# A change to a kernel

A Trainium2 kernel in raw Bass. Each change is traced through the code before it is run; then its result is given, and at the end why.

## The inputs

From the reference program:

~~~python
D_MODEL = 2048
BATCH = 1
SEQ = 256
DEPTH = 1
DEC_BATCH = 8
DEC_SEQ = 4
PAST_LEN = 2048
PAGE_SIZE = 128
D_MIX = D_MODEL
D_MLSTM = D_MIX // 2
N_HEADS = 4
HEAD_DIM = D_MLSTM // N_HEADS
D_CONV = D_MIX - D_MLSTM
CONV_WIDTH = 31
D_FF = 5632
CHUNK = 64
EPS = 1e-6
FFN_RES = 0.5
D_IN = 4 * D_MLSTM + 2 * D_CONV + 2 * N_HEADS
kernel_name = "hymba_mlstm_conformerconv_macaron_step"
_drawn_inputs = setup_inputs
def setup_inputs(seed: int = 0) -> dict:
    key = jax.random.key(seed)
    ks = iter(jax.random.split(key, 40))
    nrm = lambda shape, s: jax.random.normal(next(ks), shape, jnp.float32) * s
    gain = lambda shape: 1.0 + nrm(shape, 0.05)
    Lr = DEPTH
    b_f = jnp.broadcast_to(jnp.linspace(3.0, 6.0, N_HEADS, dtype=jnp.float32), (Lr, N_HEADS)) + nrm((Lr, N_HEADS), 0.01)
    return {
        "x_prompt": nrm((BATCH, SEQ, D_MODEL), 1.0),
        "x_sample": nrm((DEC_BATCH, DEC_SEQ, D_MODEL), 1.0),
        "state_mlstm_C": nrm((Lr, DEC_BATCH, N_HEADS, HEAD_DIM, HEAD_DIM), 0.1),
        "state_mlstm_n": nrm((Lr, DEC_BATCH, N_HEADS, HEAD_DIM), 0.1),
        "state_mlstm_m": nrm((Lr, DEC_BATCH, N_HEADS), 1.0),
        "state_conv": nrm((Lr, DEC_BATCH, CONV_WIDTH - 1, D_CONV), 0.5),
        "g_ffn1_pre": gain((Lr, D_MODEL)),
        "w_ffn1_gate": nrm((Lr, D_MODEL, D_FF), D_MODEL ** -0.5),
        "w_ffn1_up": nrm((Lr, D_MODEL, D_FF), D_MODEL ** -0.5),
        "w_ffn1_down": nrm((Lr, D_FF, D_MODEL), D_FF ** -0.5),
        "g_ffn1_post": gain((Lr, D_MODEL)),
        "g_mix_pre": gain((Lr, D_MODEL)),
        "w_in": nrm((Lr, D_MODEL, D_IN), D_MODEL ** -0.5),
        "b_igate": nrm((Lr, N_HEADS), 0.1),
        "b_fgate": b_f,
        "w_dw": nrm((Lr, CONV_WIDTH, D_CONV), CONV_WIDTH ** -0.5),
        "b_dw": nrm((Lr, D_CONV), 0.02),
        "g_conv_ln": gain((Lr, D_CONV)),
        "b_conv_ln": nrm((Lr, D_CONV), 0.02),
        "w_out": nrm((Lr, D_MIX, D_MODEL), D_MIX ** -0.5),
        "g_mix_post": gain((Lr, D_MODEL)),
        "g_ffn2_pre": gain((Lr, D_MODEL)),
        "w_ffn2_gate": nrm((Lr, D_MODEL, D_FF), D_MODEL ** -0.5),
        "w_ffn2_up": nrm((Lr, D_MODEL, D_FF), D_MODEL ** -0.5),
        "w_ffn2_down": nrm((Lr, D_FF, D_MODEL), D_FF ** -0.5),
        "g_ffn2_post": gain((Lr, D_MODEL)),
    }
def setup_inputs(seed=0):
    import zlib
    import numpy as np
    out = dict(_drawn_inputs(seed))
    spreads = {}
    factors = {'b_dw': 3.473, 'b_conv_ln': 7.614, 'g_ffn2_post': 3.455}
    for name, (base, spread) in spreads.items():
        noise = np.random.default_rng([zlib.crc32(name.encode()), seed]).standard_normal(out[name].shape)
        drawn = base * np.exp(spread * noise) if base else spread * noise
        out[name] = __import__('jax').numpy.asarray(drawn.astype(out[name].dtype))
    for name, factor in factors.items():
        out[name] = (out[name] * factor).astype(out[name].dtype)
    return out
~~~

## The kernel

This version passes the check below. Parts that the changes do not touch are left out, as marked.

~~~python
from contextlib import ExitStack
import concourse.bass as bass
import concourse.mybir as mybir
import numpy as np
F32 = mybir.dt.float32
F32R = mybir.dt.float32r
ALU = mybir.AluOpType
ACT = mybir.ActivationFunctionType
AX_X = mybir.AxisListType.X
P = 128
D_MODEL = 2048
D_FF = 5632
SEQ = 256
NB, NT = 8, 4
NS = NB * NT
TOK = SEQ + NS
H, DH = 4, 256
DC = DH // P
# ... lines 19 to 22 left out
EPS = 1e-6
XC = D_MODEL // P
CC = D_CONV // P
CH = 8
SLOTS = 4
PIECE = CH * P
FF_HALVES = (24, 20)
HEAD_TILES = 12
LOOK = 3
# ... lines 32 to 38 stand in the diff
FFN_PIECES = sum(UP_PIECES) + sum(DOWN_PIECES)
FFN_TILES = sum(2 * n + XC for n in FF_HALVES)
GATE_P, GATE_T = FFN_PIECES, FFN_TILES
HEAD_P, HEAD_T = GATE_P + XC // CH, GATE_T + 1
OUT_P, OUT_T = HEAD_P + H * HEAD_TILES * XC // CH, HEAD_T + H * HEAD_TILES
FFN2_P, FFN2_T = OUT_P + XC * XC // CH, OUT_T + XC
PIECES = FFN2_P + FFN_PIECES
# ... lines 46 to 51 left out
R_BM, R_EM, R_GK, R_WI, ROWS = 0, TOK, 2 * TOK, 3 * TOK, 3 * TOK + NS
# ... lines 53 to 61 left out
TAP_PAIRS = (4, 3, 3, 4)
TAPS_FROM = (13, 10, 10, 10)
LATE = (3, 0, 0, 3)
MIX_FROM = (FIRST - 1) * XC // CH
# ... lines 66 to 77 left out
TILE_KINDS = tile_kinds()
def tile_of(h, kind):
    return HEAD_T + TILE_KINDS.index((h, kind))
# ... lines 81 to 89 stand in the diff
class Chain:
    def __init__(self, eng, sem):
        self.eng, self.sem, self.base, self.k, self.i, self.per = eng, sem, 0, 0, None, 0
    def link(self, ins):
        ins.then_inc(self.sem, 1)
        self.k += 1
        self.eng.wait_ge(self.sem, at(self.base + self.k, self.per, self.i))
    def enter(self, i, per):
        self.base, self.k, self.i, self.per = self.base + self.k, 0, i, per
    def leave(self, times):
        assert self.k == self.per, (self.k, self.per)
        self.base, self.k, self.i, self.per = self.base + self.per * times, 0, None, 0
def hybrid_layer_kernel(nc, stream, x_in, vecs, gate_vec, c_in, n_in, conv_in,
                        y_out, cp_out, np_out, cs_out, ns_out, m_out, conv_out):
    with ExitStack() as ctx:
        def sb(name, shape, dt=F32):
            return ctx.enter_context(nc.sbuf_tensor(name, shape, dt))
        def sem(name):
            return ctx.enter_context(nc.semaphore(name))
# ... lines 109 to 113 left out
        vec = sb("vec", [P, VEC])
        ones = sb("ones", [P, P])
        ident = sb("ident", [P, P])
        rstd = sb("rstd", [P, TOK])
# ... lines 118 to 123 stand in the diff
        pad_bytes = -(-4 * PADT // 32) * 32
        def place(name, shape, dt=F32, where=None):
            t = nc.alloc_sbuf_tensor_at(name, shape, dt, offset=where if where is not None else arena[0])
            if where is None:
# ... lines 128 to 151 left out
        rows = place("rows", [H, ROWS])
# ... lines 153 to 183 left out
        rowc = ssq[0:H, :]
        ysum = rpost
# ... lines 186 to 192 stand in the diff
        hi_ready = sem("hi_ready")
        lo_ready = [sem(f"lo_ready{s}") for s in range(SLOTS)]
        piece_done = sem("piece_done")
        tile_evicted = sem("tile_evicted")
# ... lines 197 to 204 stand in the diff
        pads_ready, az_ready, e_ready, e1_ready, ln_ready = (sem("pads_ready"), sem("az_ready"), sem("e_ready"),
                                                             sem("e1_ready"), sem("ln_ready"))
# ... lines 207 to 223 left out
        c_landed, out_stored, small_stored = sem("c_landed"), sem("out_stored"), sem("small_stored")
# ... lines 225 to 233 left out
        def gain(name, c):
            k = GAINS.index(name) * XC + c
            return vec[:, k:k + 1]
# ... lines 237 to 253 left out
        def _(sp):
            sp.dma_start(vec[:, :], vecs).then_inc(vec_landed, 16)
            for what, n in (("w", 0), ("x", 0), ("w", 1), ("x", 1), ("w", 2), ("w", 3), ("x", 2), ("x", 3)):
                if what == "w":
                    sp.dma_start(raw[:, n, :], stream[n]).then_inc(landed[n], 16)
                else:
                    sp.dma_start(x[:, 4 * n:4 * n + 4, :], x_in[:, 4 * n:4 * n + 4, :]).then_inc(x_landed[n], 16)
            with sp.Fori(1, PIECES // SLOTS) as m:
                for s in range(SLOTS):
                    sp.wait_ge(lo_ready[s], m * 1)
                    sp.dma_start(raw[:, s, :], stream[m * SLOTS + s]).then_inc(landed[s], 16)
# ... lines 265 to 275 stand in the diff
            sp.wait_ge(cp_stored, 16 * H)
            sp.wait_ge(small_stored, 32)
        @block.tensor
        def _(pe):
            def tile_start(T, per, i):
                if i is None and T in SPARE_BANK:
                    return
                if i is not None or T >= 4:
                    pe.wait_ge(tile_evicted, at(T - 7 if i is None and T - 4 in SPARE_BANK else T - 3, per, i))
# ... lines 285 to 304 left out
            def project_first(T, g, x_from):
                for t in range(FIRST):
                    tile_start(T + t, 0, None)
                for f in range(FIRST * XC):
# ... lines 309 to 314 left out
                    last = multiply(T + t, g + n, j, k, xh, xl, k == 0, k == XC - 1)
                    if j == CH - 1:
                        last.then_inc(piece_done, 1)
# ... lines 318 to 325 stand in the diff
                    if k == 0:
                        tile_start(T + t, tper, i)
# ... lines 328 to 330 left out
                    last = multiply(T + t, g + f // CH, f % CH, k, hh, hl, k == 0, k == n_chunks - 1)
                    if f % CH == CH - 1:
                        last.then_inc(piece_done, 1)
            def ffn(g, T, h_from, x_from, sums):
                for half, n in enumerate(FF_HALVES):
# ... lines 336 to 344 stand in the diff
                        start = 2
                    with pe.Fori(start, n // 2) as i:
                        for q in range(4):
                            project(T + q, g + 2 * q, 4, 8, i)
                    T, g = T + 2 * n, g + UP_PIECES[half]
                    tiles = 4 if half == 0 else 8
                    with pe.Fori(0, XC // tiles) as i:
                        down(T, g, 0, tiles, n, tiles, tiles * n // CH, i, h_from)
                    T, g, h_from = T + XC, g + DOWN_PIECES[half], h_from + n
                return g, T
# ... lines 355 to 365 stand in the diff
                    pe.wait_ge(args_ready, 1)
                    pe.wait_ge(rows_ready, 4)
                    pe.wait_ge(tile_evicted, tile_of(0, "k0") + 1)
# ... lines 369 to 373 left out
                pe.matmul(bank[5][:, 0:half], pick, rows[:, 0:half], start=True, stop=True).then_inc(rowsT_done, 1)
# ... lines 375 to 485 left out
            def between(p, j):
                for h in range(H):
# ... lines 488 to 500 left out
                        attend(h)
# ... lines 502 to 510 stand in the diff
                    ln_squares()
            for p in range(MIX_FROM, MIX):
# ... lines 513 to 516 left out
                for j in range(CH):
                    k = p % 2 * CH + j
                    last = multiply(T, g, j, k, xh, xl, k == 0, k == XC - 1)
# ... lines 520 to 555 left out
            for q in range(4):
                for n in range(DC):
                    last = multiply(OUT_T + q, OUT_P + 7, DC * q + n, early + n, mh, ml, False, n == DC - 1)
# ... lines 559 to 561 left out
            def out_half(T, g, lo, i):
                piece_start(g, 8, i)
                for j in range(CH):
                    if lo:
                        last = multiply_conv(T, g, j, j, j == CH - 1)
                    else:
                        last = multiply(T, g, j, j, mh, ml, j == 0, False)
                last.then_inc(piece_done, 1)
            with pe.Fori(1, XC // 4) as i:
                for q in range(4):
                    tile_start(OUT_T + q, 4, i)
# ... lines 573 to 585 stand in the diff
                if g >= PIECES:
                    return
                act.wait_ge(landed[g % SLOTS], at(16 * (g // SLOTS + 1), 16 * per // SLOTS, i))
# ... lines 589 to 598 stand in the diff
                        if splits[p] == c:
                            split_hi(g + p)
                    if n_new is None:
                        act.wait_ge(x_landed[c // 4], 16)
                    else:
                        act.wait_ge(x_new, n_new + c + 1)
                    act.activation(xh[:, c, :], x[:, c, :], ACT.Copy, scale=gain(pre, c)).then_inc(x_hi, 1)
                    if n_new is not None or c % 2:
                        act.activation(y[:, c, :], x[:, c, :], ACT.Square).then_inc(xsq_ready, 1)
            def ffn(g, T, f_from, sq_from, norm_at):
                for half, n in enumerate(FF_HALVES):
                    def gate_up(i, T, f, k, before, after):
                        for p in before:
                            split_hi(p, 8, i)
                        act.wait_ge(tile_evicted, at(T + 1, 4, i))
                        if i is not None or f >= 1:
                            act.wait_ge(gated, at(f, 2, i))
                        act.activation(scr[:, 2, :], scr[:, f % 2, :], ACT.Sigmoid).then_inc(sig_ready, 1)
                        for p in after:
                            split_hi(p, 8, i)
                        act.wait_ge(h_f32, at(f + 1, 2, i))
                        act.activation(hh[:, k, :], scr[:, 4, :], ACT.Copy).then_inc(h_hi, 1)
# ... lines 621 to 627 stand in the diff
                        gate_up(None, T + 6, f_from + 3, 3, (g + 17,), (g + 18,))
                    with act.Fori(2 - 2 * half, n // 2) as i:
                        for jj in range(2):
                            g4 = g + 4 * jj
                            gate_up(i, T + 2 * jj, f_from + jj, i * 2 + jj, (g4 + 3, g4 + 4), (g4 + 5, g4 + 6))
                    T, g = T + 2 * n, g + UP_PIECES[half]
# ... lines 634 to 662 stand in the diff
            def gate_logs():
                act.wait_ge(az_ready, 1)
                act.activation(gt[:, 3, :], gt[:, 2, :], ACT.Exp, scale=-1.0).then_inc(e_ready, 1)
# ... lines 666 to 765 left out
            def ln_part(p):
# ... lines 767 to 783 left out
                if p in (97, 98):
                    n = p - 97
                    act.wait_ge(piece_done, OUT_P)
                    act.wait_ge(ln_silu, 4 * (n + 1))
                    act.activation(xh[:, 4 * n:4 * n + 4, :], yc[:, 4 * n:4 * n + 4, :], ACT.Copy).then_inc(ln_hi, 1)
# ... lines 789 to 795 stand in the diff
                    gate_rows()
# ... lines 797 to 802 left out
                for h in range(H):
                    conv_part(h, p - CONV_AT[h])
                    head_part(h, p - KEYS_AT[h])
# ... lines 806 to 850 stand in the diff
                                         in1=xh[:, c, :].bitcast(F32), op0=ALU.mult, op1=ALU.subtract)\
                   .then_inc(x_ready, 1)
            def x_operands(g, pre, n_x, splits):
                for c in range(XC):
                    for p in splits:
# ... lines 856 to 887 stand in the diff
                while n:
                    ins = dve.tensor_tensor(y[:, 0:n, :], y[:, 0:n, :], y[:, n:2 * n, :], ALU.add)
                    if n > 1:
                        link(ins)
                    else:
                        ins.then_inc(xsq_sum, 1)
                    n //= 2
            def evict_scaled(T, tper, i, out, k=None):
                src = bank[tile_bank(T)][:, 0:TOK]
                if k is None:
                    ins = dve.tensor_tensor(out, src, rstd[:, :], ALU.mult)
                else:
                    ins = dve.scalar_tensor_tensor(out=out, in0=src, scalar=k, in1=rstd[:, :], op0=ALU.mult,
# ... lines 901 to 903 left out
            def ffn(g, T, f_from, norm_at):
                for half, n in enumerate(FF_HALVES):
                    def gate_up(i, T, f, k, done, before, between):
                        for p in before:
                            split_lo(p, 8, i)
                        dve.wait_ge(piece_done, at(done[0], 8, i))
                        evict_scaled(T, 4, i, scr[:, f % 2, :])
                        for p in between:
                            split_lo(p, 8, i)
                        dve.wait_ge(piece_done, at(done[1], 8, i))
                        evict_scaled(T + 1, 4, i, scr[:, 3, :])
                        dve.wait_ge(gated, at(f + 1, 2, i))
                        dve.tensor_tensor(scr[:, 4, :], scr[:, 5 + f % 2, :], scr[:, 3, :], ALU.mult).then_inc(h_f32, 1)
                        dve.wait_ge(h_hi, at(f + 1, 2, i))
                        dve.tensor_tensor(hl[:, k, :], scr[:, 4, :], hh[:, k, :].bitcast(F32), ALU.subtract)\
# ... lines 919 to 926 stand in the diff
                        gate_up(None, T + 6, f_from + 3, 3, (g + 14, g + 16), (), (g + 18,))
                    with dve.Fori(2 - 2 * half, n // 2) as i:
                        for jj in range(2):
                            g4 = g + 4 * jj
                            gate_up(i, T + 2 * jj, f_from + jj, i * 2 + jj, (g4 + 2, g4 + 4), (g4 + 4,), (g4 + 6,))
                    T, g = T + 2 * n, g + UP_PIECES[half]
                    tiles = 4 if half == 0 else 8
                    per = tiles * n // CH
                    loops = XC // tiles
                    with dve.Fori(0, loops if g + per * loops < PIECES else loops - 1) as i:
                        down_body(g, T, tiles, n, per, i, half, 0)
                    if g + per * loops >= PIECES:
                        down_body(g + per * (loops - 1), T + tiles * (loops - 1), tiles, n, per, None, half,
                                  tiles * (loops - 1))
                    T, g, f_from = T + XC, g + DOWN_PIECES[half], f_from + n
            def down_body(g, T, tiles, n, per, i, half, d0):
                t = 0
                for p in range(per):
                    split_lo(g + p + LOOK, per, i)
                    if (p + 1) * CH >= (t + 1) * n:
                        dve.wait_ge(piece_done, at(g + p + 1, per, i))
                        out = y[:, at(d0 + t, tiles, i), :]
                        src = bank[(T + t) % 4][:, 0:TOK]
                        if half == 0:
                            ins = dve.tensor_copy(out, src)
                        else:
                            ins = dve.tensor_tensor(out, src, out, ALU.add)
                        ins.then_inc(tile_evicted, 1)
                        t += 1
            def evict(p):
# ... lines 957 to 965 left out
                elif kind[0] == "b":
                    if 2 * h + j:
                        dve.wait_ge(sigb_ready, 2 * h + j)
                    ins = dve.tensor_tensor(scr[:, 1, :], src, rstd[:, :], ALU.mult)
                elif kind[0] == "k":
                    ins = dve.scalar_tensor_tensor(out=qkvo[:, 1, j, :], in0=src, scalar=DH ** -0.5, in1=rstd[:, :],
                                                   op0=ALU.mult, op1=ALU.mult)
                elif kind[0] == "v":
                    ins = dve.tensor_tensor(qkvo[:, 2, j, :], src, rstd[:, :], ALU.mult)
                elif kind[0] == "q":
                    ins = dve.tensor_tensor(qkvo[:, 0, j, :], src, rstd[:, :], ALU.mult)
                else:
                    if 2 * h + j:
                        dve.wait_ge(osig_ready, 2 * h + j)
                    ins = dve.tensor_tensor(scr[:, 3, :], src, rstd[:, :], ALU.mult)
                ins.then_inc(tile_evicted, 1)
            dve.wait_ge(vec_landed, 16)
# ... lines 983 to 993 stand in the diff
            dve.tensor_tensor(g_in, gates[0:H, 0:TOK], rstd[0:H, :], ALU.mult)
            dve.tensor_tensor(g_f, gates[32:32 + H, 0:TOK], rstd[32:32 + H, :], ALU.mult).then_inc(tile_evicted, 1)
            dve.wait_ge(tile_evicted, GATE_T + 1)
# ... lines 997 to 1205 left out
            for t in range(4):
                if t < 3:
                    dve.wait_ge(out0_done, t + 1)
                else:
                    dve.wait_ge(piece_done, OUT_P + 8)
                out_evict(t, None)
            with dve.Fori(1, XC // 4) as i:
                for p in range(8):
                    split_lo(OUT_P + p + LOOK, 8, i)
# ... lines 1215 to 1232 stand in the diff
                                   ALU.subtract).then_inc(lo_ready[g % SLOTS], 1)
            def clear_ssq(k):
                if k:
# ... lines 1236 to 1258 stand in the diff
                        pool.wait_ge(sig_ready, at(f + 1, 2, i))
                        pool.tensor_tensor(scr[:, 5 + f % 2, :], scr[:, f % 2, :], scr[:, 2, :], ALU.mult)\
                            .then_inc(gated, 1)
                        split_lo(after, 8, i)
                    if half == 0:
                        gate_up(None, f_from, g + 11, g + 13)
                        gate_up(None, f_from + 1, g + 12, g + 14)
                        gate_up(None, f_from + 2, g + 15, g + 16)
                        gate_up(None, f_from + 3, g + 17, g + 18)
                    with pool.Fori(2 - 2 * half, n // 2) as i:
                        for jj in range(2):
                            gate_up(i, f_from + jj, g + 4 * jj + 3, g + 4 * jj + 5)
                    T, g = T + 2 * n, g + UP_PIECES[half]
                    tiles = 4 if half == 0 else 8
                    per = tiles * n // CH
# ... lines 1274 to 1291 stand in the diff
            pool.wait_ge(pool_chain, 1)
            pool.affine_select(out=ident[:, :], in_=ident[:, :], compare_op=ALU.not_equal, fill=1.0, base=0,
                               pattern=[[-1, P]], channel_multiplier=1).then_inc(consts_ready, 1)
            for c in range(XC):
                for p in START_SPLITS:
                    if START_SPLITS[p] == c:
                        split_lo(p)
                if c % 2 == 0:
                    pool.wait_ge(x_landed[c // 4], 16)
# ... lines 1301 to 1307 stand in the diff
            pool.memset(lfm[:, :], -3.0e38)
            pool.memset(igp[:, :], 0.0)
# ... lines 1310 to 1367 left out
            for p in range(MIX_FROM, MIX + 8):
                split_lo(HEAD_P + p + LOOK)
                if p == 9:
                    pool.wait_ge(norm_sum, 3)
                    pool.memset(wt[:, SEQ + P:SEQ + P + NS], 0.0).then_inc(wz_ready, 1)
# ... lines 1373 to 1379 left out
            pool.wait_ge(nn_ready, H)
# ... lines 1381 to 1399 stand in the diff
    out = chunks[flat[:, :, 1], :, flat[:, :, 0], :]
    return np.ascontiguousarray(out.transpose(0, 2, 1, 3)).reshape(len(flat), P, PIECE)
def _order(tiles, first):
    return [(t, k) for k in range(XC) for t in tiles[:first]] + [(t, k) for t in tiles[first:] for k in range(XC)]
def _ffn_pieces(gate, up, down):
# ... lines 1405 to 1407 left out
    for n in FF_HALVES:
        tiles = [t for f in range(f0, f0 + n) for t in (f, up_tile + f)]
# ... lines 1410 to 1423 left out
    per = D_MLSTM // P
    q0, k0, v0, o0, a0, b0 = (n * per for n in range(6))
    firsts = {"a": a0, "b": b0, "k": k0, "v": v0, "q": q0, "o": o0}
    tiles = [firsts[kind[0]] + DC * h + int(kind[1]) for h, kind in TILE_KINDS]
# ... lines 1428 to 1473 left out
~~~

## The check

Each version is built for the chip and then run in the instruction-level simulator with its race detector on. The run must end, and the outputs must be finite and agree with the reference within bounds. A version can fail by a data race, a semaphore race, a deadlock, NaN or inf, wrong values, a read of memory that it has not written, or a refusal by the build. The simulator fills memory that was never written with NaN and refuses most reads of bytes that still belong to an earlier tile.

## Change 1, to the kernel above

~~~diff
--- before.py
+++ after.py
@@ -32,7 +32,10 @@
 SQ_BUFS = 2
 START_SPLITS = {0: 0, 1: 1, 2: 3, 3: 5, 4: 8, 5: 10, 6: 12, 7: 14, 8: 15, 9: 15}
 NEXT_SPLITS = {4: 4, 5: 6, 6: 8, 7: 10, 8: 12, 9: 14}
-NEXT_LOW = {4: 6, 5: 9, 6: 10, 7: 13, 8: 14, 9: 16}
+NEXT_LOW = {4: 6, 5: 8, 6: 10, 7: 12, 8: 14, 9: 16}
+LAST_GROUPS = ((0, 4), (4, 8), (8, 10), (10, 12))
+LAST_POOL = ((12, 14), (14, 16))
+BLOCKS = (0, P, TOK - P)
 FIRST = 4
 UP_PIECES = [2 * n * XC // CH for n in FF_HALVES]
 DOWN_PIECES = [XC * n // CH for n in FF_HALVES]
@@ -81,9 +84,11 @@
 SPARE_BANK = {4: 5, 5: 6, GATE_T: 5, tile_of(0, "k0"): 6, FFN2_T + 4: 5, FFN2_T + 5: 6}
 def tile_bank(T):
     return SPARE_BANK.get(T, T % 4)
-def dve_splits(g):
+def dve_splits(g, i=None):
     if HEAD_P + MIX_FROM + LOOK <= g < HEAD_P + MIX + 8:
         return g - HEAD_P - LOOK in DVE_LO
+    if i is None and (GATE_P + 4 <= g <= GATE_P + 9 or FFN2_P + 4 <= g <= FFN2_P + 9):
+        return True
     return g % 2 == 0
 def at(base, per, i):
     return base if i is None else i * per + base
@@ -118,6 +123,9 @@
         rpost = sb("rpost", [P, TOK])
         ssq = sb("ssq", [P, TOK])
         warm = sb("warm", [P, 8])
+        nvar = sb("nvar", [P, 4])
+        nsd = sb("nsd", [P, 4])
+        nfac = sb("nfac", [P, 4])
         sq = sb("sq", [P, 2, TOK])
         scr = sb("scr", [P, 7, TOK])
         arena = [-(-nc.sbuf_base // 32) * 32]
@@ -186,7 +194,8 @@
         qct = sq[:, :, :].rearrange("p a t -> p (a t)")[:, 0:2 * DH]
         hm = sq
         kv4 = cpr[:, :, :].rearrange("p c e -> p (c e)").rearrange("p (a c m) -> p a c m", a=2, c=DC)
-        bank = [ctx.enter_context(nc.psum_tensor(f"bank{i}", [P, 512], F32)) for i in range(8)]
+        psum = ctx.enter_context(nc.psum_tensor("bank", [P, 8, 512], F32))
+        bank = [psum[:, i, :] for i in range(8)]
         landed = [sem(f"piece_landed{s}") for s in range(SLOTS)]
         x_landed = [sem(f"x_landed{c}") for c in range(4)]
         vec_landed, small_landed = sem("vec_landed"), sem("small_landed")
@@ -197,8 +206,11 @@
         consts_ready = sem("consts_ready")
         x_hi, x_ready, x_new = sem("x_hi"), sem("x_ready"), sem("x_new")
         sq_ready, ssq_added, ssq_clear = sem("sq_ready"), sem("ssq_added"), sem("ssq_clear")
-        xsq_ready, xsq_sum, t_ready, rpost_ready = sem("xsq_ready"), sem("xsq_sum"), sem("t_ready"), sem("rpost_ready")
+        xsq_ready, xsq_sum, t_ready = sem("xsq_ready"), sem("xsq_sum"), sem("t_ready")
         norm_sum, norm_var, norm_sd = sem("norm_sum"), sem("norm_var"), sem("norm_sd")
+        norm_fac, norm_row, rstd_ready, rpost_ready = (sem("norm_fac"), sem("norm_row"), sem("rstd_ready"),
+                                                       sem("rpost_ready"))
+        y_scaled, y_new, y_pool, pool_t = sem("y_scaled"), sem("y_new"), sem("y_pool"), sem("pool_t")
         sig_ready, gated, h_f32, h_hi, h_ready = (sem("sig_ready"), sem("gated"), sem("h_f32"),
                                                   sem("h_hi"), sem("h_ready"))
         dve_chain, pool_chain = sem("dve_chain"), sem("pool_chain")
@@ -265,11 +277,14 @@
             for g in range(PIECES // SLOTS * SLOTS, PIECES):
                 sp.wait_ge(lo_ready[g % SLOTS], g // SLOTS)
                 sp.dma_start(raw[:, g % SLOTS, :], stream[g]).then_inc(landed[g % SLOTS], 16)
-            groups = ((0, 4), (4, 8), (8, 12), (12, 14), (14, 16))
-            for a, b in groups:
-                sp.wait_ge(x_new, 2 * XC + b)
+            for n, (a, b) in enumerate(LAST_GROUPS):
+                sp.wait_ge(y_new, n + 1)
                 sp.dma_start(y_out[:, a:b, :], x[:, a:b, :]).then_inc(out_stored, 16)
-            sp.wait_ge(out_stored, 16 * len(groups))
+                if 0 < n <= len(LAST_POOL):
+                    c, d = LAST_POOL[n - 1]
+                    sp.wait_ge(y_pool, n)
+                    sp.dma_start(y_out[:, c:d, :], x[:, c:d, :]).then_inc(out_stored, 16)
+            sp.wait_ge(out_stored, 16 * (len(LAST_GROUPS) + len(LAST_POOL)))
             sp.wait_ge(m_stored, 32)
             sp.wait_ge(conv_stored, 16 * H)
             sp.wait_ge(cs_stored, 16 * H)
@@ -318,8 +333,27 @@
             def keep_warm(n, out=bank[5]):
                 for _ in range(n):
                     pe.matmul(out[:, 0:P], ones[:, :], ones[:, :], start=True, stop=True)
-            def column_sums(out, src):
-                pe.matmul(out, ones[:, :], src, start=True, stop=True).then_inc(norm_sum, 1)
+            def token_sums(src, first, last):
+                for c, lo in enumerate(BLOCKS):
+                    mm = pe.matmul(bank[7][:, c:c + 1], src[:, lo:lo + P], ones[:, 0:1], start=first and c == 0,
+                                   stop=last, skip_group_check=True)
+                if last:
+                    mm.then_inc(norm_sum, 1)
+            def norm_row_to(k, banks):
+                pe.wait_ge(norm_fac, k + 1)
+                for b in banks:
+                    for c, (lo, n) in enumerate(((0, P), (P, P), (2 * P, NS))):
+                        mm = pe.matmul(bank[b][:, lo:lo + n], nfac[:, c:c + 1].broadcast_to([P, P]),
+                                       ident[:, P - n:P], start=True, stop=True)
+                    mm.then_inc(norm_row, 1)
+            def post_norm(stage, k, banks, idle):
+                pe.wait_ge(ssq_added, SQ_BUFS + (XC - 1) * (stage + 1))
+                token_sums(ssq, True, False)
+                keep_warm(idle)
+                pe.wait_ge(sq_ready, XC * (stage + 1))
+                token_sums(sq[:, 1, :], False, True)
+                keep_warm(idle)
+                norm_row_to(k, banks)
             def down(T, g, per_tile, tiles, n_chunks, tper, gper, i, h_from):
                 for f in range(tiles * n_chunks):
                     t, k = divmod(f, n_chunks)
@@ -336,9 +370,11 @@
                     start = 0
                     if half == 0:
                         def square_sum(k):
-                            if k == CH - 1:
+                            if k == 10:
                                 pe.wait_ge(xsq_sum, sums)
-                                column_sums(bank[4][:, 0:TOK], y[:, 0, :])
+                                token_sums(y[:, 0, :], True, True)
+                            if k == XC - 1:
+                                norm_row_to(2 * sums - 2, (4,))
                         project_first(T, g, x_from)
                         for q in range(FIRST, 2 * FIRST):
                             project(T + q, g + 2 * q, 0, 0, None, square_sum if q == FIRST else None)
@@ -355,11 +391,8 @@
             pe.wait_ge(consts_ready, 1)
             keep_warm(16)
             ffn(0, 0, 0, 0, 1)
+            post_norm(0, 1, (4,), 4)
             keep_warm(8)
-            pe.wait_ge(ssq_added, SQ_BUFS + XC)
-            column_sums(bank[4][:, 0:TOK], ssq[:, :])
-            keep_warm(20)
-            pe.wait_ge(norm_var, 2)
             project_first(GATE_T, GATE_P, XC)
             def broadcast_rows(h):
                 if h == 0:
@@ -502,9 +535,11 @@
                     b = updates.get((k - LATE[h], j))
                     if b is not None:
                         update_memory(h, b)
-                if (p, j) == (MIX_FROM, CH - 1):
+                if (p, j) == (MIX_FROM + 1, 2):
                     pe.wait_ge(xsq_sum, 2)
-                    column_sums(bank[4][:, 0:TOK], y[:, 0, :])
+                    token_sums(y[:, 0, :], True, True)
+                if (p, j) == (MIX_FROM + 1, CH - 1):
+                    norm_row_to(2, (4,))
                 if (p, j) == (88, 5):
                     ln_mean()
                 if (p, j) == (92, 2):
@@ -573,13 +608,10 @@
                     out_half(OUT_T + q, OUT_P + q, False, i)
                 for q in range(4):
                     out_half(OUT_T + q, OUT_P + 4 + q, True, i)
+            post_norm(1, 3, (4,), 4)
             keep_warm(8)
-            pe.wait_ge(ssq_added, SQ_BUFS + 2 * XC)
-            column_sums(bank[4][:, 0:TOK], ssq[:, :])
-            keep_warm(20)
             ffn(FFN2_P, FFN2_T, sum(FF_HALVES), 2 * XC, 3)
-            pe.wait_ge(ssq_added, SQ_BUFS + 3 * XC)
-            column_sums(bank[4][:, 0:TOK], ssq[:, :])
+            post_norm(2, 5, (4, 5), 4)
         @block.scalar
         def _(act):
             def split_hi(g, per=0, i=None):
@@ -589,10 +621,14 @@
                 if g >= SLOTS or i is not None:
                     act.wait_ge(piece_done, at(g - 3, per, i))
                 act.activation(whi[:, g % SLOTS, :], raw[:, g % SLOTS, :], ACT.Copy).then_inc(hi_ready, 1)
+            def sqrt_table(k):
+                act.activation(warm[:, k:k + 1], ones[:, 0:1], ACT.Sqrt)
             def norm_root(k, scale):
-                act.activation(warm[:, k:k + 1], ones[:, 0:1], ACT.Sqrt)
                 act.wait_ge(norm_var, k + 1)
-                act.activation(scr[:, 6, :], scr[:, 5, :], ACT.Sqrt, scale=scale).then_inc(norm_sd, 1)
+                act.activation(nsd[:, 0:3], nvar[:, 0:3], ACT.Sqrt, scale=scale).then_inc(norm_sd, 1)
+            def copy_rstd(k, rows):
+                act.wait_ge(norm_row, rows)
+                act.activation(rstd[:, :], bank[4][:, 0:TOK], ACT.Copy).then_inc(rstd_ready, 1)
             def x_operands(g, pre, n_new, splits):
                 for c in range(XC):
                     for p in splits:
@@ -621,7 +657,9 @@
                     if half == 0:
                         split_hi(g + 10)
                         split_hi(g + 11)
+                        sqrt_table(norm_at)
                         norm_root(norm_at, 1.0)
+                        copy_rstd(norm_at, norm_at + 1)
                         gate_up(None, T, f_from, 0, (g + 12,), (g + 13,))
                         gate_up(None, T + 2, f_from + 1, 1, (), (g + 14,))
                         gate_up(None, T + 4, f_from + 2, 2, (g + 15,), (g + 16,))
@@ -634,29 +672,35 @@
                     tiles = 4 if half == 0 else 8
                     per = tiles * n // CH
                     loops = XC // tiles
-                    last = g + per * loops == PIECES
-                    with act.Fori(0, loops - last) as i:
-                        down_body(g, T, tiles, n, per, i, half, sq_from, 0)
-                    if last:
-                        d = tiles * (loops - 1)
-                        down_body(g + per * (loops - 1), T + d, tiles, n, per, None, half, sq_from + d, d)
+                    if half == 0:
+                        with act.Fori(0, loops) as i:
+                            down_body(g, T, tiles, n, per, i, half, 0, 0, norm_at)
+                    else:
+                        for i in range(loops):
+                            d = tiles * i
+                            down_body(g + per * i, T + d, tiles, n, per, None, half, sq_from, d, norm_at + 1)
                     T, g, f_from = T + XC, g + DOWN_PIECES[half], f_from + n
-            def down_body(g, T, tiles, n, per, i, half, sq_from, d0):
+            def down_body(g, T, tiles, n, per, i, half, sq_from, d0, norm_at):
                 t = 0
                 for p in range(per):
                     split_hi(g + p + LOOK, per, i)
                     if (p + 1) * CH >= (t + 1) * n:
                         if half == 1:
-                            act.wait_ge(tile_evicted, at(T + t + 1, tiles, i))
-                            act.wait_ge(ssq_added, at(SQ_BUFS + sq_from + t - 1, tiles, i))
-                            act.activation(sq[:, (sq_from + t) % 2, :], y[:, at(d0 + t, tiles, i), :],
-                                           ACT.Square).then_inc(sq_ready, 1)
+                            c = d0 + t
+                            if c == XC - 1:
+                                sqrt_table(norm_at)
+                            act.wait_ge(tile_evicted, T + t + 1)
+                            act.wait_ge(ssq_added, SQ_BUFS + sq_from + c - 1)
+                            act.activation(sq[:, c % 2, :], y[:, c, :], ACT.Square).then_inc(sq_ready, 1)
+                            if norm_at == 5:
+                                act.activation(y[:, c, :], y[:, c, :], ACT.Copy, scale=gain("g_ffn2_post", c))\
+                                   .then_inc(y_scaled, 1)
                         t += 1
             act.wait_ge(vec_landed, 16)
             x_operands(0, "g_ffn1_pre", None, START_SPLITS)
             ffn(0, 0, 0, 0, 0)
+            norm_root(1, 4.0)
             split_hi(GATE_P + 3)
-            norm_root(1, 4.0)
             x_operands(GATE_P, "g_mix_pre", 0, NEXT_SPLITS)
             split_hi(GATE_P + 10)
             act.dma_start(upad[:, :, DEC_AT:UP_W], conv_in[0]).then_inc(hist_landed, 16)
@@ -789,7 +833,9 @@
             for p in range(MIX_FROM, MIX + 8):
                 split_hi(HEAD_P + p + LOOK)
                 if p == MIX_FROM:
+                    sqrt_table(2)
                     norm_root(2, 1.0)
+                    copy_rstd(2, 3)
                 if p == 9:
                     gate_logs()
                 if p == 12:
@@ -806,45 +852,48 @@
                     gate_part(h, p - GATE_O_AT[h])
             def out_squares(t, first, i):
                 act.wait_ge(tile_evicted, at(OUT_T + t + 1, 4, i))
-                n = XC + t
-                act.wait_ge(ssq_added, at(SQ_BUFS + n - 1, 4, i))
+                act.wait_ge(ssq_added, at(SQ_BUFS + XC - 1 + t - 1, 4, i))
                 if first:
                     act.wait_ge(mix_ready, 2 * H)
-                act.activation(sq[:, n % 2, :], y[:, at(t, 4, i), :], ACT.Square).then_inc(sq_ready, 1)
+                act.activation(sq[:, t % 2, :], y[:, at(t, 4, i), :], ACT.Square).then_inc(sq_ready, 1)
             for t in range(4):
                 out_squares(t, True, None)
-            with act.Fori(1, XC // 4) as i:
+            with act.Fori(1, XC // 4 - 1) as i:
                 for p in range(8):
                     split_hi(OUT_P + p + LOOK, 8, i)
                     if p >= 4:
                         out_squares(p - 4, False, i)
+            for p in range(8):
+                split_hi(OUT_P + p + LOOK, 8, XC // 4 - 1)
+                if p == 7:
+                    sqrt_table(3)
+                if p >= 4:
+                    out_squares(p - 4, False, XC // 4 - 1)
+            norm_root(3, 1.0)
             split_hi(FFN2_P + 3)
-            norm_root(3, 1.0)
             x_operands(FFN2_P, "g_ffn2_pre", XC, NEXT_SPLITS)
             act.wait_ge(cs_stored, 16 * H)
             act.wait_ge(cp_stored, 16 * H)
-            ffn(FFN2_P, FFN2_T, sum(FF_HALVES), 2 * XC, 4)
+            ffn(FFN2_P, FFN2_T, sum(FF_HALVES), 2 * (XC - 1), 4)
             norm_root(5, 4.0)
+            act.wait_ge(norm_row, 7)
+            act.activation(rpost[:, :], bank[5][:, 0:TOK], ACT.Copy).then_inc(rpost_ready, 1)
         @block.vector
         def _(dve):
             chain = Chain(dve, dve_chain)
             link = chain.link
             def split_lo(g, per=0, i=None):
-                if g >= PIECES or not dve_splits(g):
+                if g >= PIECES or not dve_splits(g, i):
                     return
                 dve.wait_ge(hi_ready, at(g + 1, per, i))
                 dve.tensor_tensor(wlo[:, g % SLOTS, :], raw[:, g % SLOTS, :], whi[:, g % SLOTS, :].bitcast(F32),
                                   ALU.subtract).then_inc(lo_ready[g % SLOTS], 1)
-            def norm_factor(k, out):
+            def norm_factor(k):
                 dve.wait_ge(norm_sum, k + 1)
-                dve.tensor_scalar(scr[:, 5, :], bank[4][:, 0:TOK], 1.0 / D_MODEL, EPS, ALU.mult, ALU.add)\
+                dve.tensor_scalar(nvar[:, 0:3], bank[7][:, 0:3], 1.0 / D_MODEL, EPS, ALU.mult, ALU.add)\
                    .then_inc(norm_var, 1)
                 dve.wait_ge(norm_sd, k + 1)
-                ins = dve.reciprocal(out[:, :], scr[:, 6, :])
-                if out is rpost:
-                    ins.then_inc(rpost_ready, 1)
-                else:
-                    link(ins)
+                dve.reciprocal(nfac[:, 0:3], nsd[:, 0:3]).then_inc(norm_fac, 1)
             def x_lo(pre, c, n_x):
                 dve.wait_ge(x_hi, n_x + c + 1)
                 dve.scalar_tensor_tensor(out=xl[:, c, :], in0=x[:, c, :], scalar=gain(pre, c),
@@ -856,32 +905,35 @@
                         if splits[p] == c:
                             split_lo(g + p)
                     x_lo(pre, c, n_x)
-            def residual(g, post, pre, n_x, n_new):
+            def residual(g, k, post, pre, n_x, n_new):
+                dve.wait_ge(norm_row, k + 1)
                 for c in range(XC + 1):
                     if c < XC:
                         for p in NEXT_LOW:
                             if NEXT_LOW[p] == c:
                                 split_lo(g + p)
+                        t = bank[6 + c % 2][:, 0:TOK]
+                        if c > 1:
+                            dve.wait_ge(x_new, n_new + c - 1)
+                        dve.scalar_tensor_tensor(out=t, in0=y[:, c, :], scalar=gain(post, c), in1=bank[4][:, 0:TOK],
+                                                 op0=ALU.mult, op1=ALU.mult).then_inc(t_ready, 1)
                         dve.wait_ge(t_ready, n_new + c + 1)
-                        dve.scalar_tensor_tensor(out=x[:, c, :], in0=scr[:, c % 4, :], scalar=gain(post, c),
-                                                 in1=x[:, c, :], op0=ALU.mult, op1=ALU.add).then_inc(x_new, 1)
+                        dve.tensor_tensor(x[:, c, :], t, x[:, c, :], ALU.add).then_inc(x_new, 1)
                     if c:
                         x_lo(pre, c - 1, n_x)
-            def last_residual(post, n_new):
-                dve.wait_ge(rpost_ready, 3)
-                mine = range(2, XC, 3)
-                theirs = 0
-                for c in range(XC):
-                    if c + 1 in mine:
-                        if c + 1 > mine[0]:
-                            dve.wait_ge(x_new, n_new + c - 1)
-                        link(dve.tensor_tensor(scr[:, 4, :], y[:, c + 1, :], rpost[:, :], ALU.mult))
-                    if c not in mine:
-                        theirs += 1
-                        dve.wait_ge(t_ready, n_new + theirs)
-                    t = scr[:, 4 if c in mine else c % 4, :]
-                    dve.scalar_tensor_tensor(out=x[:, c, :], in0=t, scalar=gain(post, c),
-                                             in1=x[:, c, :], op0=ALU.mult, op1=ALU.add).then_inc(x_new, 1)
+                for p in NEXT_LOW:
+                    if NEXT_LOW[p] >= XC:
+                        split_lo(g + p)
+            def last_residual():
+                dve.wait_ge(norm_row, 6)
+                dve.wait_ge(y_scaled, LAST_GROUPS[-1][1])
+                for n, (a, b) in enumerate(LAST_GROUPS):
+                    if n:
+                        dve.wait_ge(y_new, n)
+                    t = psum[:, 0:b - a, 0:TOK]
+                    row = bank[4][:, 0:TOK].unsqueeze(1).broadcast_to([P, b - a, TOK])
+                    link(dve.tensor_tensor(t, y[:, a:b, :], row, ALU.mult))
+                    dve.tensor_tensor(x[:, a:b, :], t, x[:, a:b, :], ALU.add).then_inc(y_new, 1)
             def square_tree(k):
                 dve.wait_ge(xsq_ready, k)
                 n = XC // 2
@@ -919,8 +971,9 @@
                            .then_inc(h_ready, 1)
                     if half == 0:
                         split_lo(g + 10)
-                        norm_factor(norm_at, rstd)
+                        norm_factor(norm_at)
                         dve.wait_ge(piece_done, g + 8)
+                        dve.wait_ge(rstd_ready, norm_at // 2 + 1)
                         gate_up(None, T, f_from, 0, (g + 8, g + 8), (), (g + 12,))
                         gate_up(None, T + 2, f_from + 1, 1, (g + 8, g + 8), (), (g + 14,))
                         gate_up(None, T + 4, f_from + 2, 2, (g + 10, g + 12), (), (g + 16,))
@@ -983,11 +1036,12 @@
             x_operands(0, "g_ffn1_pre", 0, START_SPLITS)
             square_tree(XC)
             ffn(0, 0, 0, 0)
-            norm_factor(1, rpost)
-            residual(GATE_P, "g_ffn1_post", "g_mix_pre", XC, 0)
+            norm_factor(1)
+            residual(GATE_P, 1, "g_ffn1_post", "g_mix_pre", XC, 0)
             square_tree(2 * XC)
             split_lo(GATE_P + 10)
-            norm_factor(2, rstd)
+            norm_factor(2)
+            dve.wait_ge(rstd_ready, 2)
             dve.wait_ge(piece_done, HEAD_P + MIX_FROM)
             g_in, g_f, g_az, g_e, g_ln, g_lf, g_arg = (gt[:, k, :] for k in range(7))
             gates = bank[tile_bank(GATE_T)]
@@ -1215,18 +1269,18 @@
                     if p >= 4:
                         dve.wait_ge(piece_done, at(OUT_P + p + 1, 8, i))
                         out_evict(p - 4, i)
-            norm_factor(3, rpost)
-            residual(FFN2_P, "g_mix_post", "g_ffn2_pre", 2 * XC, XC)
+            norm_factor(3)
+            residual(FFN2_P, 3, "g_mix_post", "g_ffn2_pre", 2 * XC, XC)
             square_tree(3 * XC)
             dve.wait_ge(cs_stored, 16 * H)
             dve.wait_ge(cp_stored, 16 * H)
             ffn(FFN2_P, FFN2_T, sum(FF_HALVES), 4)
-            norm_factor(5, rpost)
-            last_residual("g_ffn2_post", 2 * XC)
+            norm_factor(5)
+            last_residual()
         @block.gpsimd
         def _(pool):
             def split_lo(g, per=0, i=None):
-                if g >= PIECES or dve_splits(g):
+                if g >= PIECES or dve_splits(g, i):
                     return
                 pool.wait_ge(hi_ready, at(g + 1, per, i))
                 pool.tensor_tensor(wlo[:, g % SLOTS, :], raw[:, g % SLOTS, :], whi[:, g % SLOTS, :].bitcast(F32),
@@ -1236,23 +1290,11 @@
                     pool.wait_ge(norm_sum, 2 * k)
                 pool.memset(ssq[:, :], 0.0).then_inc(ssq_clear, 1)
                 pool.wait_ge(ssq_clear, k + 1)
-            def add_sq(n, per=0, i=None):
-                pool.wait_ge(sq_ready, at(n + 1, per, i))
-                pool.tensor_tensor(ssq[:, :], ssq[:, :], sq[:, n % 2, :], ALU.add).then_inc(ssq_added, 1)
-                pool.wait_ge(ssq_added, at(SQ_BUFS + n + 1, per, i))
-            def times_rpost(n_new, c):
-                if n_new + c >= 4:
-                    pool.wait_ge(x_new, n_new + c - 3)
-                pool.tensor_tensor(scr[:, c % 4, :], y[:, c, :], rpost[:, :], ALU.mult).then_inc(t_ready, 1)
-            def residual(g, k, n_new):
-                pool.wait_ge(rpost_ready, k + 1)
-                for c in range(XC + 1):
-                    for p in NEXT_LOW:
-                        if NEXT_LOW[p] == c:
-                            split_lo(g + p)
-                    if c < XC:
-                        times_rpost(n_new, c)
-            def ffn(g, T, f_from, sq_from, k):
+            def add_sq(stage, t, per=0, i=None):
+                pool.wait_ge(sq_ready, at(XC * stage + t + 1, per, i))
+                pool.tensor_tensor(ssq[:, :], ssq[:, :], sq[:, t % 2, :], ALU.add).then_inc(ssq_added, 1)
+                pool.wait_ge(ssq_added, at(SQ_BUFS + (XC - 1) * stage + t + 1, per, i))
+            def ffn(g, T, f_from, stage, k):
                 for half, n in enumerate(FF_HALVES):
                     def gate_up(i, f, before, after):
                         split_lo(before, 8, i)
@@ -1274,18 +1316,20 @@
                     loops = XC // tiles
                     if half == 0:
                         clear_ssq(k)
-                    with pool.Fori(0, loops if g + per * loops < PIECES else loops - 1) as i:
-                        down_body(g, tiles, n, per, i, half, sq_from)
-                    if g + per * loops >= PIECES:
-                        down_body(g + per * (loops - 1), tiles, n, per, None, half, sq_from + tiles * (loops - 1))
+                    if half == 0:
+                        with pool.Fori(0, loops) as i:
+                            down_body(g, tiles, n, per, i, half, stage, 0)
+                    else:
+                        for i in range(loops):
+                            down_body(g + per * i, tiles, n, per, None, half, stage, tiles * i)
                     T, g, f_from = T + XC, g + DOWN_PIECES[half], f_from + n
-            def down_body(g, tiles, n, per, i, half, sq_from):
+            def down_body(g, tiles, n, per, i, half, stage, d0):
                 t = 0
                 for p in range(per):
                     split_lo(g + p + LOOK, per, i)
                     if (p + 1) * CH >= (t + 1) * n:
-                        if half == 1:
-                            add_sq(sq_from + t, tiles, i)
+                        if half == 1 and d0 + t < XC - 1:
+                            add_sq(stage, d0 + t)
                         t += 1
             pool.memset(ident[:, :], 0.0).then_inc(pool_chain, 1)
             pool.memset(ones[:, :], 1.0).then_inc(ssq_added, SQ_BUFS)
@@ -1301,7 +1345,6 @@
                     pool.tensor_tensor(y[:, c, :], x[:, c, :], x[:, c, :], ALU.mult).then_inc(xsq_ready, 1)
             ffn(0, 0, 0, 0, 0)
             split_lo(GATE_P + 3)
-            residual(GATE_P, 0, 0)
             pool.dma_start(gv[:, :], gate_vec).then_inc(small_landed, 16)
             pool.dma_start(n0[:, :, :, :], n_in).then_inc(small_landed, 16)
             pool.memset(lfb[:, :], 0.0)
@@ -1381,19 +1424,25 @@
             pool.dma_start(ns_out, nns[:, :, :, :]).then_inc(small_stored, 16)
             pool.dma_start(np_out, nnp[:, :, :]).then_inc(small_stored, 16)
             for t in range(4):
-                add_sq(XC + t)
-            with pool.Fori(1, XC // 4) as i:
+                add_sq(1, t)
+            with pool.Fori(1, XC // 4 - 1) as i:
                 for p in range(8):
                     split_lo(OUT_P + p + LOOK, 8, i)
                     if p >= 4:
-                        add_sq(XC + p - 4, 4, i)
+                        add_sq(1, p - 4, 4, i)
+            for p in range(8):
+                split_lo(OUT_P + p + LOOK, 8, XC // 4 - 1)
+                if 4 <= p < 7:
+                    add_sq(1, p - 4, 4, XC // 4 - 1)
             split_lo(FFN2_P + 3)
-            residual(FFN2_P, 1, XC)
-            ffn(FFN2_P, FFN2_T, sum(FF_HALVES), 2 * XC, 2)
-            pool.wait_ge(rpost_ready, 3)
-            for c in range(XC):
-                if c % 3 != 2:
-                    times_rpost(2 * XC, c)
+            ffn(FFN2_P, FFN2_T, sum(FF_HALVES), 2, 2)
+            pool.wait_ge(rpost_ready, 1)
+            pool.wait_ge(y_scaled, XC)
+            for n, (a, b) in enumerate(LAST_POOL):
+                row = rpost[:, :].unsqueeze(1).broadcast_to([P, b - a, TOK])
+                pool.tensor_tensor(y[:, a:b, :], y[:, a:b, :], row, ALU.mult).then_inc(pool_t, 1)
+                pool.wait_ge(pool_t, n + 1)
+                pool.tensor_tensor(x[:, a:b, :], y[:, a:b, :], x[:, a:b, :], ALU.add).then_inc(y_pool, 1)
 def _pieces(w, order):
     chunks = w.reshape(w.shape[0] // P, P, w.shape[1] // P, P)
     flat = np.array(order).reshape(-1, CH, 2)
~~~

### Trace

1. Hunks in order.
- Constants: `NEXT_LOW`, `LAST_GROUPS`, `LAST_POOL`, `BLOCKS=(0,128,160)`. `dve_splits(g, i)` gives pieces +4..+9 of GATE_P and FFN2_P to the vector engine.
- New SBUF `nvar`, `nsd`, `nfac`; one PSUM tensor [P,8,512]; new semaphores.
- SP: output in six DMAs, on `y_new` and `y_pool`.
- PE: `token_sums` into bank 7, `norm_row_to` into bank 4 (and 5), `post_norm`; the square hook moves to k 10 and 15, and in the mixer to p=7.
- Scalar: small root, `copy_rstd`, unrolled half-1 down, `y_scaled`, peeled last OUT trip.
- Vector: small factor, `residual` through banks 6 and 7, `last_residual` through banks 0..3.
- Pool: 15 adds per stage, no `residual`, final four chunks.

2. Legality. The PSUM tensor is 8·2 KiB = 16 KiB, exactly all banks, one per index. Residual: in0 `y` (SBUF), in1 bank 4, then `t` (PSUM) with `x` (SBUF). The last residual pairs `y` with the bank 4 row, then `t` with `x`. Each instruction has one PSUM tensor input, which the Trainium skill's PSUM page requires. Pool touches only `rpost`, `y`, `x`. SBUF grows by 48 bytes plus padding; the total cannot be formed.

3. Do the sums and rows line up? `token_sums` has lhsT=`src[:, lo:lo+P]` and rhs `ones[:, 0:1]`, so output partition m of column c is token lo+m. Column 2 starts at 160; partitions 96..127 are tokens 256..287. `norm_row_to` gives out[m,j]=nfac[P-n+j, c]; for n=32 that is nfac[96+j, 2], token 256+j. Blocks 128+128+32=288. Correct.

4. Written-bits: only c=0 of the first pass has `start`. It clears bank 7's bits, columns 1 and 2 then overwrite, and the second pass (`first=False`) adds. `keep_warm` in between uses bank 5, so no other clear reaches bank 7. For the rows, each column block has its own start and none accumulates later; cleared bits leave data intact.

5. Square counts. Pool adds t=0..14: `ssq_added` = 2+15(stage+1), what `post_norm` waits for (17, 32, 47). Chunk 15 goes to `sq[:, 1, :]`, read by PE after `sq_ready` 16, 32, 48. The scalar engine before chunk c waits 2+15·stage+c-1: for c=15, 14 adds, including chunk 13, the last user of slot 1. For stage 1, c=0, it waits 16, one short of all 17; does add 14 of stage 0 still read slot 0? PE waited 17 before `norm_sum` 2, and the scalar engine passed `norm_root(1)` after it. Closed. In OUT the loop covers i=1,2 and the peeled trip i=3 with t=0..2 on Pool and 0..3 on scalar: adds 12..14, squares 12..15. The vector loop still runs i=1..3 on its own.

6. Norm semaphores. `norm_row`: k=0..4 give 1..5; k=5 with banks (4,5) gives 6, 7. Waits: copies 1, 3, 5; residuals 2, 4; last residual 6; scalar final 7. `rstd_ready` waits 1, 2, 3. `rpost_ready` is raised once, waited at 1. `nfac` is rewritten only after the next `norm_sum`, which follows PE's row matmuls in order; `nvar` and `nsd` are held by the var/sd exchange. All agree.

7. Deadlock at k=15 in tile T+4? PE waits `norm_fac`. Vector needs `split_lo(g+10)` and `norm_sum` from k=10. Scalar needs `split_hi(g+11)`, which waits `piece_done` g+8, reached by the first four tiles (8 pieces). Raw slot g+11 needs lo of g+7, long split. No dependence on piece g+9 finishing. In the mixer, scalar at p=6 issues hi for HEAD_P+9=275, waiting `piece_done` 272=GATE_P+8, again finished by the first group; then root and copy. No cycle.

8. Deadlock in `residual`? Scalar hi of piece 4 at c=4 waits piece 0, hence x chunks 0,1; vector takes its lo at c=6 with x_lo 0..4 issued. Piece 5: hi at 6 needs chunks 2,3, lo at 8. Piece 8: hi at 12 needs piece 4, chunks 8,9, with lo of 4 issued at c=6; lo at 14. Piece 9: hi at 14 needs piece 5, lo after the loop through `NEXT_LOW[p] >= XC`. Each cycle opens.

9. Does each piece get exactly one lo split? FFN_PIECES=96+48+80+40=264; HEAD_P 266, OUT_P 362, FFN2_P 394. GATE_P+3=267 and FFN2_P+3=397 are odd: Pool. Pieces 268..273 and 398..403: vector, with Pool's calls removed. GATE_P+10=274: even, vector. Half-1 down is unrolled on Pool but looped on vector; per=20 is even, so parity agrees, and lookahead ends at 266, outside the special range. OUT's peeled trip passes i=3 with the loop's base g, so the decision matches vector's.

10. Residual banks. Chunk c writes bank 6+c%2 after `x_new` n+c-1, i.e. after the add of c-2; the add waits `t_ready`. Can PE write bank 6 meanwhile? FFN2_T+5 uses it, but after the first four tiles consumed all 16 x chunks, and `x_lo(15)` follows `x_new` 32. tile k0 also uses bank 6; the body of `tile_kinds` is left out. `firsts` lists a, b before k, which is consistent with k0 after the first group (tiles 120..123) but does not prove it. If k0 sat among 121..123, PE and vector would meet in bank 6. This stays a residual risk. Bank 7 is next written after `xsq_sum`, after the residual. Bank 5 (GATE_T) is not used by the residual.

11. Pool lost its `rpost_ready` wait before `memset(lfb)` and the small DMAs. Can they overwrite live FFN operands? Pool first runs `split_lo(GATE_P+3)`, waiting `hi_ready` 268. Scalar's `split_hi(GATE_P+3)` now follows `norm_root(1)` and waits `piece_done` 264, so all FFN1 matmuls are complete. Overlap with `y` or `scr` would already have met the old vector and scalar work of the residual; exact placements and Pool lines 1310 to 1367 are left out.

12. Ending. Scalar squares y[c], then scales it in place and increments `y_scaled`; `tile_evicted` orders the vector write before both. Vector waits 12, Pool 16. Gain times row (root of 4·var gives 0.5) preserves the formula. Vector's t uses banks 0..3, whose last evictions precede `y_scaled` and `norm_row` 6; `y_new` n protects reuse, `link` protects t. Scalar reads bank 5 while vector reads bank 4: different banks. SP covers 0..12 and 12..16, six DMAs, waiting 96.

13. The riskiest access is the residual's scratch in banks 6 and 7, closed against FFN2 by the `x_new`/`x_ready` chain and, for the gate stage, resting on k0's place in the order. Next is Pool's earlier start, closed by `hi_ready` 268. No printed line shows a fault; the forecast is a pass, a bank race being the main alternative.

Verdict before the run: it passes the check (chance of passing: 80 in 100).

### Result

The version passed the check. It also gave the right result on a Trainium2 chip.

## Why change 1 passed

A near version deadlocked:

~~~text
DeadlockException: Deadlock detected!
simulate(): machine quiescent with 42 timeline(s) still parked — deadlock:
  core 0 I-11147: parked on SemWait { wait: SyncWait { sync_type: semaphore, id: 115, ant_name: Some("piece_done"), wait_mode: sem_ge_reg, wait_value: None, wait_reg: Some("DVE_tmp_11144") }, receive_overhead_ns: 7 }
  core 0 I-12135: parked on SemWait { wait: SyncWait { sync_type: semaphore, id: 138, ant_name: Some("sig_ready"), wait_mode: sem_ge_reg, wait_value: None, wait_reg: Some("Pool_tmp_12132") }, receive_overhead_ns: 35 }
[cut]
~~~

From that version to this one:

~~~diff
--- before.py
+++ after.py
@@ -85,10 +85,9 @@
 def tile_bank(T):
     return SPARE_BANK.get(T, T % 4)
-def dve_splits(g):
+def dve_splits(g, i=None):
     if HEAD_P + MIX_FROM + LOOK <= g < HEAD_P + MIX + 8:
         return g - HEAD_P - LOOK in DVE_LO
-    for start in (GATE_P, FFN2_P):
-        if start + 4 <= g <= start + 9:
-            return True
+    if i is None and (GATE_P + 4 <= g <= GATE_P + 9 or FFN2_P + 4 <= g <= FFN2_P + 9):
+        return True
     return g % 2 == 0
 def at(base, per, i):
@@ -885,5 +884,5 @@
             link = chain.link
             def split_lo(g, per=0, i=None):
-                if g >= PIECES or not dve_splits(g):
+                if g >= PIECES or not dve_splits(g, i):
                     return
                 dve.wait_ge(hi_ready, at(g + 1, per, i))
@@ -1282,5 +1281,5 @@
         def _(pool):
             def split_lo(g, per=0, i=None):
-                if g >= PIECES or dve_splits(g):
+                if g >= PIECES or dve_splits(g, i):
                     return
                 pool.wait_ge(hi_ready, at(g + 1, per, i))
~~~

Each weight piece needs exactly one low split, since `lo_ready` gates its slot's reload. Vector and Pool both ask `dve_splits` about the `g` they pass; inside a `Fori` that is the base index, while the piece is `at(g, per, i)`.

The fragile place is FFN2's half-0 loop, base 394. Vector calls `split_lo` there for bases 398, 400, 402 and 404; Pool for 397, 399, 401 and 403. The new range 398 to 403 is meant for the next-stage pieces split in `residual` with `i=None`. `if i is None and (...)` confines it to them, so in the loop the parity rule still gives 399, 401 and 403 to Pool.

The near version lacked that test. Pool skipped those three bases and vector's loop never calls them. At the first trip, i=2, piece 399+16=415 would get no low split, so its slot is not released and PE cannot go on. The message fits: one timeline parked on `piece_done` through a `DVE_tmp` register, another on `sig_ready` through a `Pool_tmp` register, both loop waits. It names neither piece nor trip, so 415 is the likely first loss. The deciding rule, ownership agreed by both engines at the index passed, comes from the code. FFN1's loops pass bases of at most 246 and the OUT loop passes 365 to 372, so neither meets 268 to 273 or 398 to 403.

The trace in hindsight. The forecast was right. Step 9 asked the deciding question, one low split per piece, but tested only the residual pieces, the single calls at GATE_P+3, FFN2_P+3 and GATE_P+10, the half-1 down loops and the OUT trip. It left out FFN2's half-0 loop, whose bases 397 to 404 cross 398 to 403, and never named `i is None`, so its conclusion lacked the main case. Step 13 ranked banks 6 and 7 as riskiest instead. Step 10 rested on the left-out body of `tile_kinds`, and step 11 on left-out placements and Pool lines. The pass shows no race or wrong value from either in the simulator, and the chip run gave the right result.

To carry over. When a change reassigns pieces between two engines by index range, list every call on both engines with the index actually passed. Inside a loop that is the base, so a range meant for unrolled calls can catch a loop's bases and leave pieces with no owner.
